# A change to a kernel

A Trainium2 kernel in raw Bass. Each change is traced through the code before it is run; then its result is given, and at the end why.

## The inputs

From the reference program:

~~~python
D_MODEL = 1024
BATCH = 1
SEQ = 256
DEPTH = 1
N_MEM = 256
MIX_WIDTH = D_MODEL
ML_HEADS = 4
ML_WIDTH = MIX_WIDTH // 2
ML_HEAD_DIM = ML_WIDTH // ML_HEADS
ML_CHUNK = 64
ML_CONV = 4
SWA_HEAD_DIM = 64
SWA_WIDTH = MIX_WIDTH - ML_WIDTH
SWA_HEADS = SWA_WIDTH // SWA_HEAD_DIM
SWA_KV_HEADS = SWA_HEADS // 4
SWA_GROUP = SWA_HEADS // SWA_KV_HEADS
SWA_KV_WIDTH = SWA_KV_HEADS * SWA_HEAD_DIM
WINDOW = 128
BLOCK = 128
REL_BUCKETS = 32
REL_MAX_DIST = 128
XA_HEADS = 4
XA_HEAD_DIM = D_MODEL // XA_HEADS
D_FF = 256 * ((8 * D_MODEL // 3 + 255) // 256)
FFN_CONV = 3
ALPHA = (2.0 * DEPTH) ** 0.25
BETA = (8.0 * DEPTH) ** -0.25
EPS = 1e-5
IN_SPLITS = (2 * ML_WIDTH, 3 * ML_WIDTH, 4 * ML_WIDTH, 4 * ML_WIDTH + ML_HEADS, 4 * ML_WIDTH + 2 * ML_HEADS, 4 * ML_WIDTH + 2 * ML_HEADS + SWA_WIDTH, 4 * ML_WIDTH + 2 * ML_HEADS + SWA_WIDTH + SWA_KV_WIDTH)
N_IN = IN_SPLITS[-1] + SWA_KV_WIDTH
f32 = jnp.float32
SC_WIDTH = D_MODEL // 4
SC_GROUPS = 4
SC_KERNEL = 3
def setup_inputs(seed=0):
    out = dict(first_inputs(seed))
    for name, value in second_inputs(seed + 1).items():
        if name != "x":
            out[name + "_2"] = value
    return out
def setup_inputs(seed=0):
    import zlib
    import numpy as np
    out = dict(_drawn_inputs(seed))
    spreads = {}
    factors = {'ml_conv_b': 8.0,
     'ml_i_bias': 42.468,
     'ml_norm_g': 4.99,
     'swa_sinks': 8.0,
     'ffn_conv_b': 5.156,
     'ssm_conv_b_2': 8.0,
     'ssm_d_2': 4.127,
     'ssm_norm_w_2': 5.217}
    for name, (base, spread) in spreads.items():
        noise = np.random.default_rng([zlib.crc32(name.encode()), seed]).standard_normal(out[name].shape)
        drawn = base * np.exp(spread * noise) if base else spread * noise
        out[name] = __import__('jax').numpy.asarray(drawn.astype(out[name].dtype))
    for name, factor in factors.items():
        out[name] = (out[name] * factor).astype(out[name].dtype)
    return out
~~~

## The kernel

This version passes the check below. Parts that the changes do not touch are left out, as marked.

~~~python
from contextlib import ExitStack
import numpy as np
import concourse.bass as bass
from concourse import mybir
F32 = mybir.dt.float32
F32R = mybir.dt.float32r
ALU = mybir.AluOpType
ACT = mybir.ActivationFunctionType
AX = mybir.AxisListType.X
T = 256
ALPHA = 2.0 ** 0.25
LN_EPS = 1e-5
RMS_EPS = 1e-6
BIG = 1e30
HALF = 4
NRAW = 6
NHL = 4
AHEAD = 3
VEC = {}
def _vec_layout():
    at = 0
    for name, n in (("ml_conv_w", 32), ("ml_conv_b", 8), ("ml_norm_g", 4), ("ln1_g", 8), ("ln1_b", 8),
                    ("ln2_g", 8), ("ln2_b", 8), ("ln3_g", 8), ("ln3_b", 8), ("ffn_conv_w", 132),
                    ("ffn_conv_b", 44), ("mod_b", 48), ("g_pre_mix", 8), ("g_post_mix", 8),
                    ("g_pre_ffn", 8), ("g_post_ffn", 8), ("sc_conv_w", 6), ("ssm_conv_w", 24),
                    ("ssm_conv_b", 6), ("ssm_norm_w", 4), ("ssm_d", 4), ("sinks", 8), ("w_if", 64),
                    ("w_dt", 64), ("ib", 1), ("fb", 1), ("dtb", 1), ("alog", 1), ("rel", 128)):
        VEC[name] = at
        at += n
    return at
NV = _vec_layout()
CON = {"ident": 0, "mneg": 128, "mstrict": 256, "tri": 384, "ones": 512, "o128": 640, "o256": 768,
       "o1024": 896}
NC_ = 897
class Queue:
    def __init__(self, sem):
        self.sem, self.n, self.todo, self.seen = sem, 0, [], {}
    def wait(self, *tokens):
        need = {}
        for t in tokens:
            if t is not None:
                k = id(t[0])
                if t[1] > self.seen.get(k, 0) and t[1] > need.get(k, (None, 0))[1]:
                    need[k] = t
        for k, (sem, v) in need.items():
            self.seen[k] = v
            self.todo.append(lambda e, s=sem, v=v: e.wait_ge(s, v))
    def do(self, fn, *tokens, inc=True):
        self.wait(*tokens)
        if not inc:
            self.todo.append(fn)
            return None
        self.n += 1
        self.todo.append(lambda e: fn(e).then_inc(self.sem, 1))
        return (self.sem, self.n)
    def now(self):
        return (self.sem, self.n)
class Bank:
    def __init__(self, ap):
        self.ap, self.free, self.held = ap, [], False
class Banks:
    def __init__(self, banks):
        self.banks, self.i = banks, 0
    def get(self):
        while True:
            b = self.banks[self.i % len(self.banks)]
            self.i += 1
            if not b.held:
                return b
def build(nc, A, out):
    with ExitStack() as ctx:
        def sb(name, cols, dt=F32):
            return ctx.enter_context(nc.sbuf_tensor(name, [128, cols], dt))
        def sem(name):
            return ctx.enter_context(nc.semaphore(name))
        PE, AC, DV, SP, GP = (Queue(sem(n)) for n in ("s_pe", "s_act", "s_dve", "s_sp", "s_pool"))
        con = sb("con", NC_)
        vec = sb("vec", NV)
        raw = sb("raw", NRAW * 1024)
        hir = sb("hir", NHL * 1024, F32R)
        lor = sb("lor", NHL * 1024, F32R)
        X = sb("X", 2048)[:, :].rearrange("p (k t) -> p k t", t=T)
        TE = T + 4
        INHX = sb("INH", 8 * TE, F32R)[:, :].rearrange("p (k t) -> p k t", t=TE)
        INLX = sb("INL", 8 * TE, F32R)[:, :].rearrange("p (k t) -> p k t", t=TE)
        INH, INL = INHX[:, :, 0:T], INLX[:, :, 0:T]
        HIH = sb("HIH", 22 * T, F32R)[:, :].rearrange("p (k t) -> p k t", t=T)
        HIL = sb("HIL", 22 * T, F32R)[:, :].rearrange("p (k t) -> p k t", t=T)
        SQ = sb("SQ", 1024)[:, :].rearrange("p (a n) -> p a n", a=2)
        st = sb("st", 4 * T)[:, :].rearrange("p (a t) -> p a t", t=T)
        FA_N = 60 * 256
        FA = sb("FA", FA_N)
        SMALL = sb("small", 448)
        CB = sb("cb", 1024)
        bk = [Bank(ctx.enter_context(nc.psum_tensor(f"ps{i}", [128, 512], F32))[:, :]) for i in range(8)]
        lin, att = Banks(bk[0:3]), Banks(bk[3:8])
        ROWS = [SQ[:, i // 2, (i % 2) * T:(i % 2 + 1) * T] for i in range(4)] + [st[:, i, :] for i in range(3)]
        at = [0]
        def fa(blocks):
            v = FA[:, at[0] * 256:(at[0] + blocks) * 256]
            at[0] += blocks
            assert at[0] * 256 <= FA_N, at[0]
            return v
        def fat(blocks):
            return fa(blocks).rearrange("p (k t) -> p k t", t=T)
        def C(name, n=128, p=128):
            return con[0:p, CON[name]:CON[name] + n]
        def V(name, i=0, n=1, p=128):
            return vec[0:p, VEC[name] + i:VEC[name] + i + n]
        def act(o, i, f, *w, **kw):
            return AC.do(lambda e: e.activation(o, i, f, **kw), *w)
        def tt(o, a, b, op, *w):
            return DV.do(lambda e: e.tensor_tensor(o, a, b, op), *w)
        def ts(o, a, s1, s2, op0, op1, *w):
            if op1 is None:
                return DV.do(lambda e: e.tensor_scalar(o, a, s1, None, op0), *w)
            return DV.do(lambda e: e.tensor_scalar(o, a, s1, s2, op0, op1), *w)
        def stt(o, a, s, b, op0, op1, *w):
            return DV.do(lambda e: e.scalar_tensor_tensor(out=o, in0=a, scalar=s, in1=b, op0=op0, op1=op1), *w)
        def copy(o, i, *w):
            return DV.do(lambda e: e.tensor_copy(o, i), *w)
        def recip(o, i, *w):
            return DV.do(lambda e: e.reciprocal(o, i), *w)
        def rstd(o, v, eps, *w):
            t = ts(o, v, eps, None, ALU.add, None, *w)
            return t, recip(o, o, act(o, o, ACT.Sqrt, t))
        def mm(o, l, r, *w, start=True, stop=True, inc=False):
            return PE.do(lambda e: e.matmul(o, l, r, start=start, stop=stop, skip_group_check=True), *w, inc=inc)
        def tr(o, i, ident, *w, inc=False):
            return PE.do(lambda e: e.transpose(o, i, ident), *w, inc=inc)
        nsem = [0]
        def dma(o, i, *w, s=None, q=None):
            if s is None:
                nsem[0] += 1
                s = sem(f"s_d{nsem[0]}")
            q = q or SP
            q.wait(*w)
            q.todo.append(lambda e: e.dma_start(o, i).then_inc(s, 16))
            return (s, 16)
        xT = A["xT"].rearrange("(k p) t -> p k t", p=128)
        t_xs = [dma(X[:, k:k + n, :], xT[:, k:k + n, :], q=AC) for k, n in ((0, 2), (2, 2), (4, 4))]
        t_x = t_xs[-1]
        plan = []
        mods = list(range(48))
        def add_mod(n):
            for _ in range(n):
                if mods:
                    g = mods.pop(0)
                    plan.append((("mod", g), A["mod_wT"][g * 128:(g + 1) * 128, :], 0, None))
        def plain(w, c0, k0, n):
            return [(slice(0, 128), slice(0, n), slice(0, 256),
                     w[k0 * 128:(k0 + n) * 128, c0:c0 + 256].rearrange("(k p) c -> p k c", p=128))]
        def add(key, w, c0, kt, mod=0, spread=False):
            for k0 in range(0, kt, HALF):
                n = min(HALF, kt - k0)
                plan.append(((key, k0), plain(w, c0, k0, n), n, True))
                if spread and mod:
                    add_mod(1)
                    mod -= 1
            add_mod(mod)
        def add2(key, w, c0, key1, w1, c1, kt=8, mod=0):
            for k0 in range(0, kt, HALF):
                plan.append(((key, k0), plain(w, c0, k0, HALF), HALF, True))
                plan.append(((key1, k0), plain(w1, c1, k0, HALF), HALF, True))
            add_mod(mod)
        def add_wide(key, w, c0, kt, mod=0):
            for k0 in range(0, kt, 2):
                part = (slice(0, 128), slice(0, 2), slice(0, 512),
                        w[k0 * 128:(k0 + 2) * 128, c0:c0 + 512].rearrange("(k p) c -> p k c", p=128))
                plan.append(((key, k0), [part], 2, "wide"))
            add_mod(mod)
        w_in, w_out, w2 = A["w_in"], A["w_out"], A["w_in_2"]
# ... lines 173 to 243 left out
        hfree = [[] for _ in range(NHL)]
        where = {}
        loaded = [0]
        staged = [0]
        used = [0]
        nhl = [0]
        def rawv(s, kind=True):
            return raw[:, s * 1024:(s + 1) * 1024].rearrange("p (k c) -> p k c", c=512 if kind == "wide" else 256)
        def hlv(tile, s, kind=True):
            return tile[:, s * 1024:(s + 1) * 1024].rearrange("p (k c) -> p k c", c=512 if kind == "wide" else 256)
        def load():
            i = loaded[0]
            loaded[0] += 1
            s = i % NRAW
            if plan[i][3] is None:
                rval[s] += 16
                dma(raw[:, s * 1024:(s + 1) * 1024], plan[i][1], *rfree[s], s=rsem[s])
            for ps, ks, cs, src in plan[i][1] if plan[i][3] is not None else ():
                rval[s] += 16
                dma(rawv(s, plan[i][3])[ps, ks, cs], src, *rfree[s], s=rsem[s])
            where[i] = (s, (rsem[s], rval[s]))
# ... lines 265 to 267 left out
        t_vec = dma(vec[:, :], A["vecs"])
        t_con = dma(con[:, :], A["consts"])
        t_cb = dma(CB[:, :], bass.AP(tensor=A["c"].tensor, offset=0, ap=[[0, 128], [1, 1024]]))
        MOD = SMALL[:, 168:424]
        GM = MOD[:, 72:104]
        def mod_step(g, w, t):
            col = MOD[:, g:g + 1]
            return DV.do(lambda e: e.scalar_tensor_tensor(out=w, in0=w, scalar=1.0, in1=CB[:, :], op0=ALU.mult,
                                                          op1=ALU.mult, accum_out=col), t, t_sc)
        def stage(later=False):
            i = staged[0]
            if i >= len(plan):
                return
            while loaded[0] <= min(i, len(plan) - 1):
                load()
            staged[0] += 1
            key, _, n, kind = plan[i]
            s, t = where[i]
            if kind is None:
                rfree[s] = [mod_step(key[1], raw[:, s * 1024:(s + 1) * 1024], t)]
                return
            src = rawv(s, kind)[:, 0:n, :]
            if kind:
                h = nhl[0] % NHL
                nhl[0] += 1
                hi, lo, fr = hlv(hir, h, kind)[:, 0:n, :], hlv(lor, h, kind)[:, 0:n, :], hfree[h]
                assert fr is not None, "its last reader is not issued yet"
                hfree[h] = None
            else:
                h = None
                hi, lo, fr = HIH[:, key[1]:key[1] + n, :], HIL[:, key[1]:key[1] + n, :], []
            if kind == "pairs":
                for j in range(2):
                    sv = src.rearrange("p k (g j d) -> p k g j d", g=2, j=2)[:, :, :, j, :]
                    hv, lv = (x[:, :, 128 * j:128 * j + 128].rearrange("p k (g d) -> p k g d", g=2) for x in (hi, lo))
                    a = act(hv, sv, ACT.Copy, t, *fr)
                    b = tt(lv, sv, hv.bitcast(F32), ALU.subtract, t, a, *fr)
            else:
                a = act(hi, src, ACT.Copy, t, *fr)
                def low():
                    b = tt(lo, src, hi.bitcast(F32), ALU.subtract, t, a, *fr)
                    rfree[s] = [a, b]
                    where[i] = (h, a, b)
                if later:
                    return low
                return low()
            rfree[s] = [a, b]
            where[i] = (h, a, b)
        def take(key, k0):
            while plan[used[0]][3] is None:
                used[0] += 1
            i = used[0]
            assert plan[i][0] == (key, k0), (plan[i][0], key, k0)
            used[0] += 1
            while staged[0] <= i:
                stage()
            n = sum(1 for p in plan[i + 1:staged[0]] if p[3] is not None)
            while n < AHEAD and staged[0] < len(plan) and (not plan[staged[0]][3] or hfree[nhl[0] % NHL] is not None):
                n += plan[staged[0]][3] is not None
                stage()
            return i
        def weights(key, k0):
            i = take(key, k0)
            h, a, b = where[i]
            kind = plan[i][3]
            return h, hlv(hir, h, kind), hlv(lor, h, kind), a, b
        class Inp:
            def __init__(self, hi, lo):
                self.hi, self.lo, self.tok, self.free = hi, lo, {}, []
            def put(self, k, n, src, *w):
                a = act(self.hi[:, k:k + n, :], src, ACT.Copy, *w, *self.free)
                b = tt(self.lo[:, k:k + n, :], src, self.hi[:, k:k + n, :].bitcast(F32), ALU.subtract,
                       a, *w, *self.free)
                for j in range(k, k + n):
                    self.tok[j] = (a, b)
                return b
        def three(o, lh, ll, rh, rl, start, stop, low=None):
            mm(o, lh, rh, start=start, stop=False)
            a, b = (ll, rh), (lh, rl)
            mm(o, *a, start=False, stop=False)
            PE.wait(low)
            return PE.do(lambda e: e.matmul(o, *b, start=False, stop=stop, skip_group_check=True), inc=stop)
        def run(g):
            while True:
                try:
                    next(g)
                except StopIteration as e:
                    return e.value
        def linears(keys, kt, x, outs=None):
            return run(linears_g(keys, kt, x, outs))
        def linears_g(keys, kt, x, outs=None):
            bs = [lin.get() for _ in keys]
            default = lambda p: [(p[:, 0:256], "f", lambda w, k: w[:, k, 0:128]),
                                 (p[:, 256:512], "f", lambda w, k: w[:, k, 128:256])]
            oo = [(outs or default)(b.ap) for b in bs]
            first = [True] * len(keys)
            done = [None] * len(keys)
            for b in bs:
                PE.wait(*b.free)
            for k0 in range(0, kt, HALF):
                n = min(HALF, kt - k0)
                ws = [weights(key, k0) for key in keys]
                for k in range(n):
                    kk = k0 + k
                    last = kk == kt - 1
                    for c, (h, hi, lo, ta, tb) in enumerate(ws):
                        PE.wait(ta, tb, x.tok[kk][0])
                        if oo[c][0][1] == "t":
# ... lines 376 to 412 left out
        class Late(Inp):
            def __init__(self, hi, lo, n):
                super().__init__(hi, lo)
                self.n, self.ext = n, []
            def put_scaled(self, k, src, g, *w):
                a = act(self.hi[:, k, 0:T], src, ACT.Copy, *w, *self.free, scale=g)
                self.tok[k] = (a, stt(self.lo[:, k, 0:T], src, g, self.hi[:, k, 0:T].bitcast(F32), ALU.mult, ALU.subtract,
                                      a, *w, *self.free))
            def vector(self, i, src, *w):
                h = self.hi[:, :, T + i:T + i + src.shape[2]]
                a = act(h, src, ACT.Copy, *w, *self.free)
                b = tt(self.lo[:, :, T + i:T + i + src.shape[2]], src, h.bitcast(F32), ALU.subtract, a, *w, *self.free)
                self.ext = [a, b]
# ... lines 426 to 451 left out
        def steps_of(g, n):
            for _ in range(n):
                next(g)
        def linear(key, kt, x, outs=None):
            return linears([key], kt, x, outs)[0]
        def linear_g(key, kt, x, outs=None):
            r = yield from linears_g([key], kt, x, outs)
            return r[0]
        def wide2(ap):
            return ap.rearrange("p (b t) -> p b t", t=T)
        xin = Inp(INH, INL)
# ... lines 463 to 466 left out
        def split(name, *w):
            src, hi, lo = vec[:, VEC[name]:VEC[name] + 64], HIH[:, 20, 0:64], HIL[:, 20, 0:64]
            a = act(hi, src, ACT.Copy, t_vec, *w)
            b = tt(lo, src, hi.bitcast(F32), ALU.subtract, a, *w)
            return (*(v.rearrange("p (k c) -> p k c", c=8) for v in (hi, lo)), (a, b))
        def conv2(o, ps, K, wname, bname, nb, i, *w):
            wv = lambda j, b: V(wname, j * nb + i + b)
            t = [None, None]
            for b in range(2):
                p = ps[:, b * T:(b + 1) * T]
                t[b] = act(o[:, b, :], p, ACT.Identity, *w, scale=wv(K - 1, b), bias=V(bname, i + b))
            t = [t[1], t[1]]
            for s in range(1, K):
                for b in range(2):
                    p = ps[:, b * T:(b + 1) * T]
                    t[b] = stt(o[:, b, s:T], p[:, 0:T - s], wv(K - 1 - s, b), o[:, b, s:T],
                               ALU.mult, ALU.add, t[b])
            return t
        KC = fat(8)
        VC = fa(8).rearrange("p (m c) -> p m c", m=2)
        base = at[0]
        QK = fat(8)
        VM = fa(4).rearrange("p (m c) -> p m c", m=2)
        OG = fat(4)
        SQT = fat(4)
        SKV = fat(2)
        SVT = SKV[:, 1, :].rearrange("p (m c) -> p m c", m=2)
        BI = fat(8)
        tmp0 = at[0]
        UC = SMALL[:, 0:8].rearrange("p (m h) -> p m h", m=2)
        def bias_table():
# ... lines 498 to 504 left out
            sv = nc.dram_tensor("toeplitz", [16, 8, 384], F32).ap()
# ... lines 506 to 556 left out
            def o_gate(c):
                b, t = yield from linear_g(("o", c), 8, xin)
                got["o", c] = act(OG[:, 2 * c:2 * c + 2, :], wide2(b.ap), ACT.Sigmoid, t)
                b.free = [got["o", c]]
                yield
# ... lines 562 to 591 left out
        def ml_arena():
            return fa(3).rearrange("p (h n) -> p h n", h=2), fat(2), fat(2)
# ... lines 594 to 602 left out
        EC = SMALL[:, 152:160].rearrange("p (h m) -> p h m", m=2)
        t_em = act(EC, b.ap[:, 8:16].rearrange("p (m h) -> p h m", m=2), ACT.Exp, t, t_uc, scale=-1.0)
        b.free = [t_uc, t_em]
        def across(cols, dg, *w):
            t = tt(dg.rearrange("p h (m n) -> p (h m) n", m=2), C("ident").unsqueeze(1).to_broadcast([128, 4, 128]),
                   cols.unsqueeze(2).to_broadcast([128, 4, 128]), ALU.mult, *w)
            yield 1
            b = att.get()
            return b, mm(b.ap, C("ones"), dg.rearrange("p h t -> p (h t)"), t, *b.free, inc=True)
        def mlstm(hp):
            AR, EM, DN = ml_arenas[hp]
# ... lines 614 to 643 left out
            bd, bn = att.get(), att.get()
            PE.wait(tS, t_v, *bd.free)
            n3 = wide2(bn.ap)
            one = con[:, CON["ones"]:CON["ones"] + 1]
# ... lines 648 to 691 left out
        def swa(gg, at0, fr, bo):
            at[0] = at0
            LG = fa(6).rearrange("p (j n) -> p j n", j=4)
            PT = fa(6).rearrange("p (x j q) -> p x j q", x=3, j=4)
            SM = SMALL[:, 8 + 80 * gg:40 + 80 * gg]
            mx, nm, rs, es = (SM[:, 8 * i:8 * i + 8].rearrange("p (n j) -> p n j", n=2) for i in range(4))
            P = slice(64 * gg, 64 * gg + 64)
# ... lines 699 to 750 left out
        def swa_end(bo):
            for n in range(2):
                tq = copy(SQT[:, :, n * 128:(n + 1) * 128], bo[n].ap.rearrange("p (j q) -> p j q", j=4), got["att", 0], got["att", 1])
                bo[n].free, bo[n].held = [tq], False
            mix.put(4, 4, SQT, tq)
        def rotate(gens, filler):
            gens = list(gens)
            while gens:
                for g in list(gens):
                    n = next(g, None)
                    if n is None:
                        gens.remove(g)
                    for _ in range(n or 0):
                        next(filler, None)
# ... lines 765 to 774 left out
        def resid(c, b, t, alpha=ALPHA):
            xc = X[:, 2 * c:2 * c + 2, :]
            t = stt(xc, xc, alpha, wide2(b.ap), ALU.mult, ALU.add, t, t_x)
            b.free = [t]
            return t
# ... lines 780 to 782 left out
        XS_SUM = st[:, 0:2, :]
        DG = st[:, 2:4, :].rearrange("p a (m n) -> p a m n", m=2)
        SN = SMALL[:, 424:436]
        o1024 = con[:, CON["o1024"]:CON["o1024"] + 1]
        def preload(fn):
            act(SN[0:1, 11:12], con[0:1, CON["ones"]:CON["ones"] + 1], fn, t_con)
        def part(a, q, i, *w):
            b, n = stb["b"].ap, stb["n"]
            for which, v in ((0, a), (1, q)):
                if v is None:
                    continue
                PE.wait(w[which])
                for m in range(2):
                    col = (2 * which + m) * n + i
                    t = mm(b[:, col:col + 1], v[:, m * 128:(m + 1) * 128], o1024, inc=m == 1)
            return t
        def open_stats(n):
            stb["b"], stb["n"] = att.get(), n
            PE.wait(t_con, *stb["b"].free)
# ... lines 802 to 816 left out
                    def early():
                        open_stats(2)
                        sqf[0] = sumf[0] = [part(st[:, 0, :] if mean else None, SQ[:, 0, 0:T], 0, tm, tq)]
# ... lines 820 to 829 left out
        def diag(v, i):
            return tt(DG[:, i, :, :], C("ident").unsqueeze(1).to_broadcast([128, 2, 128]),
                      v.unsqueeze(2).to_broadcast([128, 2, 128]), ALU.mult, DV.now(), t_con, *dgf[i])
        def spread(v, i):
            t = diag(v, i)
            b = att.get()
            t = mm(b.ap[:, 0:T], C("ones"), DG[:, i, :, :].rearrange("p m n -> p (m n)"), t, *b.free, inc=True)
            dgf[i] = [t]
            return b, t
# ... lines 839 to 863 left out
        UNITS = ((0, 1), (1, 1), (2, 2), (4, 2), (6, 2))
        def over(ap, n):
            return ap.unsqueeze(1).to_broadcast([128, n, T])
        def apply(bm, br, src, dst, gcol, bcol, inp, *w, dfree=None, square=None, ready=None):
            br, tr_ = br
            pend, held, fin = None, [], {}
# ... lines 870 to 916 left out
        def layer_norm(gn, bn, inp, t, square=None):
            bm, br = finish(True, LN_EPS, t)
            xs = lambda k, n: X[:, k:k + n, :]
            return apply(bm, br, xs, xs, lambda k: V(gn, k), lambda k: V(bn, k), inp, square=square)
# ... lines 921 to 925 left out
        x1.free = [PE.now()]
        layer_norm("ln1_g", "ln1_b", x1, t)
        at[0] = base
        QC = fat(8)
        PX = fa(4).rearrange("p (s n m) -> p s n m", s=2, n=2)
        PY = fa(4).rearrange("p (s m q) -> p s m q", s=2, m=2)
        SX = SMALL[:, 40:168]
        ph = [PE.now(), DV.now(), AC.now()]
# ... lines 934 to 940 left out
        oc.free = [PE.now()]
        OCF = fat(8)
# ... lines 943 to 998 left out
        x2.free = [PE.now()]
        layer_norm("ln2_g", "ln2_b", x2, t)
        FR = SMALL[:, 328:424]
        GG, BG, G2, GBN, CST = FR[:, 0:8], FR[:, 8:16], FR[:, 16:24], FR[:, 24:32], FR[:, 32:35]
        MV = FR[:, 36:42].rearrange("p (k j) -> p k j", j=3)
        CH = FR[:, 42:66]
        ones1 = con[:, CON["ones"]:CON["ones"] + 1]
        g3, b3 = V("ln3_g", n=8), V("ln3_b", n=8)
        def norm3_sums():
            stt(G2, g3, 1.0 / 1024, g3, ALU.mult, ALU.mult)
            stt(GBN, g3, 1.0 / 1024, b3, ALU.mult, ALU.mult)
            DV.do(lambda e: e.memset(MV, 1.0 / 1024))
            copy(MV[:, :, 1], G2[:, 6:8], DV.now())
            copy(MV[:, :, 2], GBN[:, 6:8])
            stt(CH[:, 0:8], b3, 1.0 / 1024, b3, ALU.mult, ALU.mult)
            DV.do(lambda e: e.tensor_reduce(CST[:, 0:1], G2, AX, ALU.add), DV.now())
            DV.do(lambda e: e.tensor_reduce(CST[:, 1:2], GBN, AX, ALU.add))
            return DV.do(lambda e: e.tensor_reduce(CST[:, 2:3], CH[:, 0:8], AX, ALU.add))
        at[0] = base
        NG = 3
        GA = [fat(2) for _ in range(NG)]
        GB = [fat(2) for _ in range(NG)]
        gfree = [[PE.now(), DV.now(), AC.now()] for _ in range(NG)]
        hid = Inp(HIH, HIL)
        hid.free = [PE.now()]
        two = linears([("up", 0), ("up", 11)], 8, x2)
        late = None
        def hid_mul(c, tgl, tc):
            return c, tt(GA[c % NG], GA[c % NG], GB[c % NG], ALU.mult, tgl, *tc)
        def hid_put(c, t):
            gfree[c % NG] = [hid.put(2 * c, 2, GA[c % NG], t)]
# ... lines 1030 to 1048 left out
        def fold():
            if sqp["fold"]:
                p, h = sqp["fold"]
                if p == 0:
                    open_stats(4)
                v = SQ[:, p % 2, 0:T]
                t = tt(v, v, SQ[:, p % 2, T:2 * T], ALU.add, h)
                sqp["t"] = part(None, v, p, None, t)
                sqf[p % 2] = [sqp["t"]]
                sqp["fold"] = None
        sqp = {"fold": None}
        def mod_bias(a, b):
            return tt(MOD[:, a:b], MOD[:, a:b], V("mod_b", a, b - a), ALU.add, DV.now())
        t_gm = stt(GM[:, 0:8], MOD[:, 8:16], 1.0, V("g_pre_mix", n=8), ALU.add, ALU.mult, mod_bias(0, 16))
# ... lines 1063 to 1065 left out
        xg.free = [PE.now()]
# ... lines 1067 to 1071 left out
        QGA, QGT = fat(2), fat(2)
        HB = fat(8)
        HF = fat(4)
        D2 = fa(1)
        ph = [PE.now(), DV.now(), AC.now()]
# ... lines 1077 to 1079 left out
        def col(m, j, n, lhs, rhs, first, last):
            return mm(Y3[:, m, j:j + n], lhs[:, m * 128:(m + 1) * 128], rhs, start=first, stop=last, inc=last)
        t_q = t_m = t_a = t_g = None
        def early_sums():
            PE.wait(*sb3.free, t_q, t_m, t_s, t_a, t_con)
            for m in range(2):
                col(m, 0, 1, st[:, 0, :], o1024, m == 0, False)
                col(m, 1, 1, A1, ones1, False, False)
                col(m, 2, 1, A2, ones1, False, False)
                col(m, 3, 1, SQ[:, 0, 0:T], o1024, False, False)
                col(m, 4, 1, QGA[:, 0, :], o1024, False, False)
# ... lines 1091 to 1126 left out
        def sums():
            PE.wait(x3_)
            for m in range(2):
                for i in range(2):
                    col(m, 0, 3, X[:, 6 + i, :], MV[:, i, :], False, False)
            PE.wait(q3, g3_)
            for m in range(2):
                for i in range(2):
                    col(m, 3, 1, SQ[:, 1, i * T:(i + 1) * T], o1024, False, False)
                    t = col(m, 4, 1, QGT[:, i, :], o1024, False, i == 1)
            sqf[0] = sqf[1] = sumf[0] = [t]
            return t
        def rows3(t):
            y = CH[:, 0:10].rearrange("p (m j) -> p m j", j=5)
            m_, q_, b_, e_, p_ = (y[:, :, j] for j in range(5))
            mm2, r, r2, s0 = (CH[:, 10 + 2 * i:12 + 2 * i] for i in range(4))
            a = copy(y, Y3, t)
            sb3.free, sb3.held = [a], False
            a = tt(mm2, m_, m_, ALU.mult, a)
            a = stt(e_, e_, LN_EPS, mm2, ALU.add, ALU.subtract, a)
            a = ts(e_, e_, LN_EPS, None, ALU.max, None, a)
            a = act(s0, e_, ACT.Sqrt, a)
            tm = diag(m_, 0)
            c = tt(q_, q_, m_, ALU.mult)
            c = stt(p_, q_, -2.0, p_, ALU.mult, ALU.add, c)
            c = stt(p_, mm2, CST[:, 0:1], p_, ALU.mult, ALU.add, c)
            d = stt(b_, m_, CST[:, 1:2], b_, ALU.mult, ALU.subtract)
            a = recip(r, s0, a)
            tr_ = diag(r, 1)
            c = tt(p_, p_, r, ALU.mult, a, c)
            c = stt(p_, b_, -2.0, p_, ALU.mult, ALU.add, c, d)
            c = tt(p_, p_, r, ALU.mult, c)
            c = ts(p_, p_, CST[:, 2:3], RMS_EPS, ALU.add, ALU.add, c)
            a = ts(p_, p_, RMS_EPS, None, ALU.max, None, c)
            a = act(s0, p_, ACT.Sqrt, a)
            a = recip(r2, s0, a)
            t2 = tt(D2.rearrange("p (m n) -> p m n", m=2), C("ident").unsqueeze(1).to_broadcast([128, 2, 128]),
                    r2.unsqueeze(2).to_broadcast([128, 2, 128]), ALU.mult, a, *ph)
            return tm, tr_, t2
        MB, RB = st[:, 0, :], st[:, 1, :]
        def rows_out(ts_):
            b = att.get()
            PE.wait(*b.free)
            for i in range(2):
                t = mm(b.ap[:, i * T:(i + 1) * T], C("ones"), DG[:, i, :, :].rearrange("p m n -> p (m n)"), ts_[i], inc=i == 1)
            dgf[0] = dgf[1] = [t]
            t = act(st[:, 0:2, :], wide2(b.ap), ACT.Copy, t)
            b.free = [t]
            return t
        h1 = Inp(HIH[:, 8:16, :], HIL[:, 8:16, :])
        h1.free = [PE.now()]
        wh, wl, tw = split("w_dt", PE.now())
        g = late_g([("q", 2), ("k", 2)], xg)
        steps_of(g, 2)
        t_sum = sums()
        tm, tr_, t_r2 = rows3(t_sum)
        steps_of(g, 2)
        t_rows = rows_out((tm, tr_))
        t_d = []
        def x3_put(c):
            xc, d = X[:, 2 * c:2 * c + 2, :], HB[:, 2 * c:2 * c + 2, :]
            t = tt(d, xc, over(MB, 2), ALU.subtract, t_rows, *ph)
            t = tt(d, d, over(RB, 2), ALU.mult, t)
            t_d.append([act(X[:, k, :], HB[:, k, :], ACT.Identity, t, t_vec, scale=V("ln3_g", k), bias=V("ln3_b", k))
                        for k in (2 * c, 2 * c + 1)][1])
        x3_put(0)
        steps_of(g, 1)
        b2 = att.get()
        b2.held = True
        t_r2 = mm(b2.ap[:, 0:T], C("ones"), D2, t_r2, *b2.free, inc=True)
        R2 = b2.ap[:, 0:T]
        units = run(g)
        def centre(i, unit, dst):
            bs, t = unit
            vs = [FR[:, 66 + 6 * i + 3 * j:69 + 6 * i + 3 * j] for j in range(2)]
            for j, b in enumerate(bs):
                a = copy(vs[j], b.ap[:, T:T + 3], t)
                a = stt(dst[:, j, :], MB, vs[j][:, 0:1], b.ap[:, 0:T], ALU.mult, ALU.subtract, a, t_rows, *ph)
                b.free, b.held = [a], False
            return vs, tt(dst, dst, over(RB, 2), ALU.mult, a)
        def settle(vs, a, dst):
            for j in range(2):
                a = stt(dst[:, j, :], dst[:, j, :], vs[j][:, 1:2], R2, ALU.subtract, ALU.mult, a, t_r2)
                t = act(dst[:, j, :], dst[:, j, :], ACT.Identity, a, scale=-1.0, bias=vs[j][:, 2:3])
            return t
        def h1_put(c):
            k = 2 * c
            d = HB[:, k:k + 2, :]
            a = tt(d, X[:, k:k + 2, :], over(R2, 2), ALU.mult, t_d[c], t_r2)
            for i in range(2):
                h = act(h1.hi[:, k + i, :], HB[:, k + i, :], ACT.Identity, a, t_gm, *h1.free,
                        scale=GM[:, k + i:k + i + 1], bias=MOD[:, k + i:k + i + 1])
            for i in range(2):
                if c < 2:
                    x = act(HB[:, k + i, :], HB[:, k + i, :], ACT.Identity, a, scale=GM[:, k + i:k + i + 1], bias=MOD[:, k + i:k + i + 1])
                else:
                    x = ts(HF[:, k - 4 + i, :], HB[:, k + i, :], GM[:, k + i:k + i + 1], MOD[:, k + i:k + i + 1], ALU.mult, ALU.add,
                           a, *ph)
            return h, x
        def h1_low(c, h, x):
            k = 2 * c
            t = tt(h1.lo[:, k:k + 2, :], HB[:, k:k + 2, :] if c < 2 else HF[:, k - 4:k - 2, :], h1.hi[:, k:k + 2, :].bitcast(F32), ALU.subtract, h, x, *h1.free)
            for i in range(2):
                h1.tok[k + i] = (h, t)
        at[0] = base2 = 0
        Z = fat(4)
        Q2, K2 = fat(2), fat(2)
        V2 = fa(2).rearrange("p (m c) -> p m c", m=2)
        XS = fat(4)
        BCT = fat(2)
        XD = fa(4).rearrange("p (m c) -> p m c", m=2)
        sc_at = at[0]
        SCB, SCC = fat(2), fat(2)
        def ev(name, dst, func=None, got=None):
            b, t = got or linear((name, 2), 8, h1)
            if func is not None:
                t = act(dst, wide2(b.ap), func, t)
            else:
                t = copy(dst, wide2(b.ap), t)
            b.free = [t]
            return t
        x3_put(1)
        p0 = h1_put(0)
        x3_put(2)
        p1 = h1_put(1)
        h1_low(0, *p0)
        x3_put(3)
        p2 = h1_put(2)
        h1_low(1, *p1)
        p3 = h1_put(3)
        h1_low(2, *p2)
        h1_low(3, *p3)
        b, t_v = linear(("v", 2), 8, h1, lambda p: [
            (p[:, 256 * m:256 * m + 256], "t", m, lambda w, k: w[:, k, :]) for m in range(2)])
        cq = [centre(i, units[i], dst) for i, dst in enumerate((Q2, K2))]
        t_v2 = copy(V2, wide2(b.ap), t_v)
        b.free = [t_v2]
        bdt = att.get()
        PE.wait(*bdt.free, *tw)
        for k in range(8):
            PE.wait(*h1.tok[k])
            tdt = three(bdt.ap[0:8, 0:T], wh[:, k, :], wl[:, k, :], h1.hi[:, k, :], h1.lo[:, k, :], k == 0, k == 7)
        t_q2 = settle(*cq[0], Q2)
        t_k2 = settle(*cq[1], K2)
        b2.held, b2.free = False, [DV.now()]
        dt, aa, ee, uu, ac, nac, one = (v[0:8, :] for v in ROWS)
        def dt_chain():
            t = ts(dt, bdt.ap[0:8, 0:T], V("dtb", p=8), None, ALU.add, None, tdt)
            bdt.free = [t]
            t = act(aa, dt, ACT.Abs, t)
            t = act(ee, aa, ACT.Exp, t, scale=-1.0)
            ta = ts(uu, ee, 1.0, None, ALU.add, None, t)
            yield
            tl = act(aa, uu, ACT.Ln, ta)
            tb = stt(ee, uu, -1.0, ee, ALU.add, ALU.subtract, ta)
            tb2 = recip(uu, uu, tb, tl)
            tb3 = tt(ee, ee, uu, ALU.mult, tb2)
            t = tt(aa, aa, ee, ALU.subtract, tb3, tl)
            t = stt(dt, dt, 0.0, aa, ALU.max, ALU.add, t)
            t_dt = t
            yield
            an = ROWS[3][0:8, 0:1]
            tA = act(an, V("alog", p=8), ACT.Exp, tb3, t_dt)
            t = ts(aa, dt, an, -1.0, ALU.mult, ALU.mult, tA, t_dt)
            to = DV.do(lambda e: e.memset(one, 1.0))
            t_ac = DV.do(lambda e: e.tensor_tensor_scan(ac, one, aa, 0.0, ALU.mult, ALU.add), t, to)
            t_nac = ts(nac, ac, -1.0, None, ALU.mult, None, t_ac)
            yield
            b = att.get()
            PE.wait(*b.free, t_nac, t_dt)
            for x, src in enumerate((dt, nac)):
                for m in range(2):
                    t = tr(b.ap[:, 16 * x + 8 * m:16 * x + 8 * m + 8], src[:, m * 128:(m + 1) * 128], con[0:8, 0:8], inc=(x == 1 and m == 1))
            t_dc = copy(MOD[:, 128:160], b.ap[:, 0:32], t)
            b.free = [t_dc]
            got["dt"] = t_dt, t_ac, t_dc
            yield
        steps = dt_chain()
        next(steps)
        t_xs = []
        silu = None
        for i, (n, dst) in enumerate((("xs0", XS[:, 0:2, :]), ("xs1", XS[:, 2:4, :]), ("bc", BCT))):
            b, t = linear((n, 2), 8, h1)
            tc = conv2(dst, b.ap, 4, "ssm_conv_w", "ssm_conv_b", 6, 2 * i, t)
            b.free = tc
            if silu:
                t_xs.append(silu())
            silu = lambda dst=dst, tc=tc: act(dst, dst, ACT.Silu, *tc)
            if i < 2:
                next(steps)
        ya = Inp(HIH[:, 0:2, :], HIL[:, 0:2, :])
        yb = Inp(HIH[:, 2:4, :], HIL[:, 2:4, :])
        yc = Inp(HIH[:, 4:8, :], HIL[:, 4:8, :])
        b, t = linear(("scc", 2), 8, h1)
        t = copy(SCC, wide2(b.ap), t)
        b.free = [t]
        t_xs.append(silu())
        b, t2_ = linear(("scx", 2), 8, h1)
        t = tt(SCC, SCC, wide2(b.ap), ALU.mult, t, t2_)
        b.free = [t]
        next(steps)
        tcc = [None, None]
        for i in range(2):
            tcc[i] = ts(SCB[:, i, :], SCC[:, i, :], V("sc_conv_w", 2 * 2 + i), None, ALU.mult, None, t)
        for s_ in (1, 2):
            for i in range(2):
                tcc[i] = stt(SCB[:, i, s_:T], SCC[:, i, 0:T - s_], V("sc_conv_w", (2 - s_) * 2 + i), SCB[:, i, s_:T],
                             ALU.mult, ALU.add, tcc[i])
        b, t2_ = linear(("scb", 2), 8, h1)
        t = tt(SCB, SCB, wide2(b.ap), ALU.mult, *tcc, t2_)
        b.free = [t]
        t_ya = ya.put(0, 2, SCB, t)
        t_dt, t_ac, t_dc = got["dt"]
        t_z = []
        for i in range(2):
            t_z.append(ev(f"z{i}", Z[:, 2 * i:2 * i + 2, :], func=ACT.Silu))
        GLS = fat(16)
        t_gl = {}
        t_br = {}
        def gates():
            def gate(c):
                b, t = yield from linear_g(("gl", c), 8, h1)
                dst = GLS[:, 2 * c:2 * c + 2, :] if c < 8 else GLC[:, 2 * c - 16:2 * c - 14, :]
                t_gl[c] = act(dst, wide2(b.ap), ACT.Sigmoid, t, *ph)
                b.free = [t_gl[c]]
                yield
            def branch(key, c, x, g):
                b, t = yield from linear_g((key, c), 2, x)
                dst = GLS[:, 2 * g:2 * g + 2, :]
                t_br[g] = tt(dst, dst, wide2(b.ap), ALU.mult, t, t_gl[g])
                b.free = [t_br[g]]
                yield
# ... lines 1359 to 1370 left out
        ZT = fa(3).rearrange("p (h n) -> p h n", h=2)
        LK = fa(3).rearrange("p (h n) -> p h n", h=2)
        LM = fa(3).rearrange("p (h n) -> p h n", h=2)
        GLC = fat(8)
        def sbreak():
            fr = []
            ms = C("mstrict").unsqueeze(1).to_broadcast([128, 2, 128])
            for hp in range(2):
                b0 = [att.get(), att.get()]
                for h in range(2):
                    P = slice(64 * h, 64 * h + 64)
# ... lines 1382 to 1411 left out
                bo = att.get()
                PE.wait(*bo.free, t, t_v2)
                for h in range(2):
                    P = slice(64 * h, 64 * h + 64)
# ... lines 1416 to 1424 left out
        CBS = fa(2)[:, 0:384]
        mn = C("mneg").unsqueeze(1).to_broadcast([128, 2, 128])
        def ssm_values():
            for m in range(2):
                b = att.get()
                PE.wait(*b.free, *t_xs)
                for k in range(4):
                    t = tr(b.ap[:, k * 128:(k + 1) * 128], XS[:, k, m * 128:(m + 1) * 128], C("ident"), inc=k == 3)
                t_xd = tt(XD[:, m, :].rearrange("p (h d) -> p h d", h=8), b.ap.rearrange("p (h d) -> p h d", h=8),
                          MOD[:, 128 + 8 * m:136 + 8 * m].unsqueeze(2).to_broadcast([128, 8, 64]), ALU.mult, t, t_dc)
                b.free = [t_xd]
            got["xd"] = t_xd
            yield 1
        def ssm_scores(gi, *w):
            P = slice(64 * gi, 64 * gi + 64)
            b = att.get()
            PE.wait(*b.free)
            mm(b.ap[:, 0:256], BCT[P, 0, 0:128], BCT[P, 1, :])
            t = mm(b.ap[:, 256:384], BCT[P, 0, 128:256], BCT[P, 1, 128:256], inc=True)
            got["cb", gi] = copy(CBS, b.ap[:, 0:384], t, *w)
            b.free = [got["cb", gi]]
# ... lines 1446 to 1489 left out
        def ssm_first():
            yield from ssm_values()
            ssm_scores(0)
            yield from ssm_pair(0, 0, AR0, 2, t_ya)
            yield from ssm_pair(0, 1, AR0, 2, got["pair", 0, 0][1])
            yield from ssm_norm(0)
# ... lines 1496 to 1504 left out
        for c in range(4):
            SGC = GLC[:, 2 * c:2 * c + 2, :]
# ... lines 1507 to 1515 left out
        MO = fat(8)
        mof = [PE.now(), DV.now(), AC.now()]
        def post(key, kt, inp, gi, waits, last):
            two = linears([(key, 0), (key, 1)], kt, inp) if kt == 8 else []
            for c in range(4):
                b, t = two[c] if c < len(two) else linear((key, c), kt, inp)
                ts_ = stats(c, wide2(b.ap), t, False)
                for i in range(2):
                    k = 2 * c + i
                    tm_ = act(MO[:, k, :], b.ap[:, i * T:(i + 1) * T], ACT.Copy, t, t_gm, *waits, scale=GM[:, gi + k:gi + k + 1])
                b.free = [tm_]
            _, (br, t) = finish(False, RMS_EPS, ts_)
# ... lines 1528 to 1544 left out
        def pre_norm(gi, si, inp, t):
            _, br = finish(False, RMS_EPS, t)
            for fn in sqp.pop("rest", ()):
                fn()
            apply(None, br, lambda k, n: X[:, k:k + n, :], lambda k, n: HB[:, k % 4:k % 4 + n, :],
                  lambda k: GM[:, gi + k:gi + k + 1], lambda k: MOD[:, si + k:si + k + 1], inp, t_gm, dfree=hb_free, ready=t_x3)
        t_md = mod_bias(16, 40)
        stt(GM[:, 8:16], MOD[:, 32:40], 1.0, V("g_pre_ffn", n=8), ALU.add, ALU.mult, t_md)
        t_gm = tt(GM[:, 16:24], MOD[:, 16:24], V("g_post_mix", n=8), ALU.mult, t_md)
        o = post("wo", 8, mg, 16, mof, False)
        h2 = Inp(INH, INL)
        h2.free = [PE.now()]
        HB = MO[:, 0:4, :]
# ... lines 1558 to 1562 left out
        GT = [fat(2) for _ in range(NG)]
        gfree = [[DV.now(), AC.now()] for _ in range(NG)]
        hd = Inp(HIH, HIL)
        hd.free = [PE.now()]
# ... lines 1567 to 1579 left out
        t_gm = tt(GM[:, 24:32], MOD[:, 40:48], V("g_post_ffn", n=8), ALU.mult, mod_bias(40, 48))
# ... lines 1581 to 1585 left out
        def _(e):
            for f in SP.todo:
                f(e)
        @block.tensor
        def _(e):
            for f in PE.todo:
                f(e)
        @block.gpsimd
        def _(e):
            for f in GP.todo:
                f(e)
        @block.scalar
        def _(e):
            for f in AC.todo:
                f(e)
        @block.vector
        def _(e):
            for f in DV.todo:
                f(e)
def _consts():
    c = np.zeros((128, NC_), np.float32)
    i = np.arange(128)
    c[:, 0:128] = np.eye(128)
    c[:, 128:256] = np.where(i[None, :] < i[:, None], BIG, 0.0)
    c[:, 256:384] = i[None, :] > i[:, None]
    c[:, 384:512] = i[:, None] > i[None, :]
    c[:, 512:640] = 1.0
    c[:, 640:768] = 1.0 / 128
    c[:, 768:896] = 1.0 / 256
    c[:, 896] = 1.0 / 1024
    return c
def _buckets():
    c = np.zeros((40, 384), np.float32)
    d = 255 - np.arange(384)
    n = np.maximum(d, 0)
    nf = np.maximum(n, 1).astype(np.float32)
    large = 16 + (np.log(nf / np.float32(16)) / np.float32(np.log(8.0)) * np.float32(16)).astype(np.int32)
    bucket = np.where(n < 16, n, np.minimum(large, 31))
    ok = (d >= 0) & (d < 128)
    c[0:32] = (bucket[None, :] == np.arange(32)[:, None]) & ok[None, :]
    c[32:40] = np.where(ok, 0.0, -BIG)[None, :]
    return c
def _vecs(a):
    v = np.zeros((128, NV), np.float32)
    def cols(name, x):
        x = np.asarray(x).reshape(-1, 128).T
        v[:, VEC[name]:VEC[name] + x.shape[1]] = x
# ... lines 1633 to 1649 left out
    v[0:32, VEC["rel"]:VEC["rel"] + 128] = np.tile(np.asarray(a["rel_bias"]), (1, 16))
    return v
def kernel(**inputs):
# ... lines 1653 to 1664 left out
    aps = {k: nc.dram_tensor(f"in_{k}", v.shape, mybir.dt.from_np(v.dtype), kind="ExternalInput").ap()
           for k, v in arrays.items()}
    out = nc.dram_tensor("out_T", (1024, 256), F32, kind="ExternalOutput").ap()
# ... lines 1668 to 1671 left out
~~~

## The check

Each version is built for the chip and then run in the instruction-level simulator with its race detector on. The run must end, and the outputs must be finite and agree with the reference within bounds. A version can fail by a data race, a semaphore race, a deadlock, NaN or inf, wrong values, a read of memory that it has not written, or a refusal by the build. The simulator fills memory that was never written with NaN and refuses most reads of bytes that still belong to an earlier tile.

## Change 1, to the kernel above

~~~diff
--- before.py
+++ after.py
@@ -119,6 +119,8 @@
             return DV.do(lambda e: e.scalar_tensor_tensor(out=o, in0=a, scalar=s, in1=b, op0=op0, op1=op1), *w)
         def copy(o, i, *w):
             return DV.do(lambda e: e.tensor_copy(o, i), *w)
+        def ptt(o, a, b, op, *w):
+            return GP.do(lambda e: e.tensor_tensor(o, a, b, op), *w)
         def recip(o, i, *w):
             return DV.do(lambda e: e.reciprocal(o, i), *w)
         def rstd(o, v, eps, *w):
@@ -313,6 +315,7 @@
                 return low()
             rfree[s] = [a, b]
             where[i] = (h, a, b)
+        ahead, lows = [AHEAD], []
         def take(key, k0):
             while plan[used[0]][3] is None:
                 used[0] += 1
@@ -322,9 +325,9 @@
             while staged[0] <= i:
                 stage()
             n = sum(1 for p in plan[i + 1:staged[0]] if p[3] is not None)
-            while n < AHEAD and staged[0] < len(plan) and (not plan[staged[0]][3] or hfree[nhl[0] % NHL] is not None):
+            while n < ahead[0] and staged[0] < len(plan) and (not plan[staged[0]][3] or hfree[nhl[0] % NHL] is not None):
                 n += plan[staged[0]][3] is not None
-                stage()
+                lows.append(stage(ahead[0] < AHEAD))
             return i
         def weights(key, k0):
             i = take(key, k0)
@@ -1182,15 +1185,22 @@
         tm, tr_, t_r2 = rows3(t_sum)
         steps_of(g, 2)
         t_rows = rows_out((tm, tr_))
-        t_d = []
-        def x3_put(c):
+        t_d = {}
+        def x3_norm(c, f):
             xc, d = X[:, 2 * c:2 * c + 2, :], HB[:, 2 * c:2 * c + 2, :]
-            t = tt(d, xc, over(MB, 2), ALU.subtract, t_rows, *ph)
-            t = tt(d, d, over(RB, 2), ALU.mult, t)
-            t_d.append([act(X[:, k, :], HB[:, k, :], ACT.Identity, t, t_vec, scale=V("ln3_g", k), bias=V("ln3_b", k))
-                        for k in (2 * c, 2 * c + 1)][1])
-        x3_put(0)
+            t_d[c] = f(d, d, over(RB, 2), ALU.mult, f(d, xc, over(MB, 2), ALU.subtract, t_rows, *ph))
+        def x3_affine(c):
+            for k in (2 * c, 2 * c + 1):
+                a = act(X[:, k, :], HB[:, k, :], ACT.Identity, t_d[c], t_vec, scale=V("ln3_g", k), bias=V("ln3_b", k))
+            t_d[c] = a
+        x3_norm(0, tt)
+        x3_norm(2, ptt)
+        x3_affine(0)
+        x3_norm(1, tt)
+        x3_norm(3, ptt)
+        ahead[0], n_low = 1, len(lows)
         steps_of(g, 1)
+        v_low, = lows[n_low:]
         b2 = att.get()
         b2.held = True
         t_r2 = mm(b2.ap[:, 0:T], C("ones"), D2, t_r2, *b2.free, inc=True)
@@ -1209,23 +1219,22 @@
                 a = stt(dst[:, j, :], dst[:, j, :], vs[j][:, 1:2], R2, ALU.subtract, ALU.mult, a, t_r2)
                 t = act(dst[:, j, :], dst[:, j, :], ACT.Identity, a, scale=-1.0, bias=vs[j][:, 2:3])
             return t
-        def h1_put(c):
+        t_h = {}
+        def h1_scale(c):
             k = 2 * c
-            d = HB[:, k:k + 2, :]
-            a = tt(d, X[:, k:k + 2, :], over(R2, 2), ALU.mult, t_d[c], t_r2)
-            for i in range(2):
-                h = act(h1.hi[:, k + i, :], HB[:, k + i, :], ACT.Identity, a, t_gm, *h1.free,
-                        scale=GM[:, k + i:k + i + 1], bias=MOD[:, k + i:k + i + 1])
-            for i in range(2):
-                if c < 2:
-                    x = act(HB[:, k + i, :], HB[:, k + i, :], ACT.Identity, a, scale=GM[:, k + i:k + i + 1], bias=MOD[:, k + i:k + i + 1])
-                else:
-                    x = ts(HF[:, k - 4 + i, :], HB[:, k + i, :], GM[:, k + i:k + i + 1], MOD[:, k + i:k + i + 1], ALU.mult, ALU.add,
-                           a, *ph)
-            return h, x
+            t_h[c] = tt(HB[:, k:k + 2, :], X[:, k:k + 2, :], over(R2, 2), ALU.mult, t_d[c], t_r2)
+        def h1_high(c):
+            for k in (2 * c, 2 * c + 1):
+                h = act(h1.hi[:, k, :], HB[:, k, :], ACT.Identity, t_h[c], t_gm, *h1.free, scale=GM[:, k:k + 1], bias=MOD[:, k:k + 1])
+            return h
+        def h1_full(c):
+            for k in (2 * c, 2 * c + 1):
+                x = ts(HF[:, k % 4, :], HB[:, k, :], GM[:, k:k + 1], MOD[:, k:k + 1], ALU.mult, ALU.add, t_h[c], t_gm, *ph, *hff[c % 2])
+            return x
         def h1_low(c, h, x):
             k = 2 * c
-            t = tt(h1.lo[:, k:k + 2, :], HB[:, k:k + 2, :] if c < 2 else HF[:, k - 4:k - 2, :], h1.hi[:, k:k + 2, :].bitcast(F32), ALU.subtract, h, x, *h1.free)
+            t = tt(h1.lo[:, k:k + 2, :], HF[:, k % 4:k % 4 + 2, :], h1.hi[:, k:k + 2, :].bitcast(F32), ALU.subtract, h, x, *h1.free)
+            hff[c % 2] = [t]
             for i in range(2):
                 h1.tok[k + i] = (h, t)
         at[0] = base2 = 0
@@ -1245,36 +1254,53 @@
                 t = copy(dst, wide2(b.ap), t)
             b.free = [t]
             return t
-        x3_put(1)
-        p0 = h1_put(0)
-        x3_put(2)
-        p1 = h1_put(1)
-        h1_low(0, *p0)
-        x3_put(3)
-        p2 = h1_put(2)
-        h1_low(1, *p1)
-        p3 = h1_put(3)
-        h1_low(2, *p2)
-        h1_low(3, *p3)
+        hff = [[], []]
+        h1_scale(0)
+        hi0 = h1_high(0)
+        f0 = h1_full(0)
+        v_low()
+        x3_affine(1)
+        h1_low(0, hi0, f0)
+        x3_affine(2)
+        h1_scale(1)
+        hi1 = h1_high(1)
+        f1 = h1_full(1)
+        h1_low(1, hi1, f1)
+        v_low = stage(True)
+        x3_affine(3)
+        h1_scale(2)
+        v_low()
+        hi2 = h1_high(2)
+        f2 = h1_full(2)
+        h1_low(2, hi2, f2)
+        h1_scale(3)
+        hi3 = h1_high(3)
+        f3 = h1_full(3)
+        h1_low(3, hi3, f3)
+        ahead[0] = AHEAD
         b, t_v = linear(("v", 2), 8, h1, lambda p: [
             (p[:, 256 * m:256 * m + 256], "t", m, lambda w, k: w[:, k, :]) for m in range(2)])
-        cq = [centre(i, units[i], dst) for i, dst in enumerate((Q2, K2))]
-        t_v2 = copy(V2, wide2(b.ap), t_v)
-        b.free = [t_v2]
         bdt = att.get()
         PE.wait(*bdt.free, *tw)
         for k in range(8):
             PE.wait(*h1.tok[k])
             tdt = three(bdt.ap[0:8, 0:T], wh[:, k, :], wl[:, k, :], h1.hi[:, k, :], h1.lo[:, k, :], k == 0, k == 7)
+        xsb = [linear_g((n, 2), 8, h1) for n in ("xs0", "xs1", "bc", "scc")]
+        t_v2 = copy(V2, wide2(b.ap), t_v)
+        b.free = [t_v2]
+        next(xsb[0])
+        cq = [centre(i, units[i], dst) for i, dst in enumerate((Q2, K2))]
         t_q2 = settle(*cq[0], Q2)
         t_k2 = settle(*cq[1], K2)
         b2.held, b2.free = False, [DV.now()]
         dt, aa, ee, uu, ac, nac, one = (v[0:8, :] for v in ROWS)
+        an = FR[0:8, 90:91]
         def dt_chain():
             t = ts(dt, bdt.ap[0:8, 0:T], V("dtb", p=8), None, ALU.add, None, tdt)
             bdt.free = [t]
             t = act(aa, dt, ACT.Abs, t)
             t = act(ee, aa, ACT.Exp, t, scale=-1.0)
+            tA = act(an, V("alog", p=8), ACT.Exp, t_vec)
             ta = ts(uu, ee, 1.0, None, ALU.add, None, t)
             yield
             tl = act(aa, uu, ACT.Ln, ta)
@@ -1285,8 +1311,6 @@
             t = stt(dt, dt, 0.0, aa, ALU.max, ALU.add, t)
             t_dt = t
             yield
-            an = ROWS[3][0:8, 0:1]
-            tA = act(an, V("alog", p=8), ACT.Exp, tb3, t_dt)
             t = ts(aa, dt, an, -1.0, ALU.mult, ALU.mult, tA, t_dt)
             to = DV.do(lambda e: e.memset(one, 1.0))
             t_ac = DV.do(lambda e: e.tensor_tensor_scan(ac, one, aa, 0.0, ALU.mult, ALU.add), t, to)
@@ -1306,7 +1330,8 @@
         t_xs = []
         silu = None
         for i, (n, dst) in enumerate((("xs0", XS[:, 0:2, :]), ("xs1", XS[:, 2:4, :]), ("bc", BCT))):
-            b, t = linear((n, 2), 8, h1)
+            b, t = run(xsb[i])
+            next(xsb[i + 1])
             tc = conv2(dst, b.ap, 4, "ssm_conv_w", "ssm_conv_b", 6, 2 * i, t)
             b.free = tc
             if silu:
@@ -1317,7 +1342,7 @@
         ya = Inp(HIH[:, 0:2, :], HIL[:, 0:2, :])
         yb = Inp(HIH[:, 2:4, :], HIL[:, 2:4, :])
         yc = Inp(HIH[:, 4:8, :], HIL[:, 4:8, :])
-        b, t = linear(("scc", 2), 8, h1)
+        b, t = run(xsb[3])
         t = copy(SCC, wide2(b.ap), t)
         b.free = [t]
         t_xs.append(silu())
~~~

### Trace

1. Hunks in order.
 - `ptt`: an elementwise op on queue `GP`, semaphore s_pool.
 - `ahead`, `lows`: `take` stages up to `ahead[0]` blocks and records what `stage` returns.
 - `x3_put` becomes `x3_norm` (DVE or Pool; X, HB, st rows 0 and 1) and `x3_affine` (ACT; HB into X). `ahead[0]` drops to 1 and one deferred low is unpacked.
 - `h1_put` splits into `h1_scale`, `h1_high`, `h1_full`; HF is reused by `k % 4`, guarded by `hff`.
 - A new order of calls, with two deferred lows of "v".
 - The "xs0", "xs1", "bc", "scc" linears become generators started early; `t_v2` moves before `centre`.
 - `an` moves from a SQ row to `FR[0:8, 90:91]`, written in the first dt step.

2. Is the Pool op legal? `f(d, xc, over(MB, 2), ALU.subtract, t_rows, *ph)` has operands X, HB and st, all SBUF tensors. R2, which lies in PSUM, is read only by DVE. The Trainium skill's GPSIMD page warns that consecutive Pool instructions are not a barrier between cores. The outer `f` carries the inner call's token, so the multiply waits on s_pool. `@block.gpsimd` replays `GP.todo`. Legal and ordered.

3. Are Pool's inputs ready? MB and RB are written by the ACT copy in `rows_out`, whose token is `t_rows`. X was last written by DVE; `sums` does `PE.wait(x3_)`, and `t_rows` descends from that through PE, DVE and ACT. The earlier users of HB's bytes are in `ph`. Both Pool norms pass `t_rows, *ph`. Closed.

4. Who touches those bytes next? For c=2, `x3_affine(2)` waits on `t_d[2]`, the Pool token, then overwrites X[4:6] and replaces `t_d[2]` by its ACT token. `h1_scale(2)` waits on that before writing HB[4:6]. c=3 is the same. For c=0 and 1 the chain is DVE, ACT, DVE. Calls run affine 0, scale 0, affine 1, affine 2, scale 1, affine 3, scale 2, scale 3, so every affine precedes its scale. Could `dt_chain` overwrite st rows 0 and 1 (`ac`, `nac`) under Pool's reads? It runs on DVE after `h1_scale(3)`, hence after both Pool norms.

5. HF slots: c=0 uses 0:2, c=1 2:4, c=2 0:2, c=3 2:4. `h1_full(2)` passes `*hff[0]`, the token of `h1_low(0)`; c=3 waits on `h1_low(1)`. `h1_low` waits on `h` (ACT, hi) and `x` (DVE, full). HB is no longer overwritten with the affine result, so `h1_high` and `h1_full` may read it at once. `t_gm` is passed to both. `hff` is bound before the first call. Values are unchanged: lo = scaled value minus rounded hi.

6. Does `v_low, = lows[n_low:]` find exactly one callable? `late_g` and the plan's construction are partly left out. Under a q/k/q/k plan, the four slots hold q0, k0, q4, k4 after the first takes, and q0's slot is unavailable until q0's last reader is issued. In the second half, take(q4) counts k4, so n=1 and nothing is staged. Then take(k4) counts 0 and stages v0 with `stage(True)`: one entry. A "mod" entry lying there would add a `None` and break the unpack; that plan text is not printed, so this remains a limited risk of refusal.

7. Deferred lows. `low` closes over its own i, s, h, a, t and fr. v0's low runs after `f0`, before `stage(True)` stages v4; v4's runs after `h1_scale(2)`. Could raw slot s be reloaded under a pending low? Here `load` runs for index i only when i is staged, and slots repeat after 6; nothing is staged between either defer and its low. Does "v" get read with a stale `where`? `linear(("v", 2), ...)` comes after both lows and after `ahead[0] = AHEAD`. From then on `stage(False)` calls `low()` itself.

8. Generators and lin banks. `bs = [lin.get() ...]` and `PE.wait(*b.free)` run at the first `next`. If the units of `g` hold lin banks, xs0 may land on v's own bank; `b.free = [t_v2]` is set before `next(xsb[0])`, so matmul waits for that copy. Could `lin.get` spin forever because `centre` has not released the units? The v linear just obtained an unheld bank under the same holds, and nothing new is held since. It returns.

9. In the loop, i=0: finish xs0, start xs1, then `conv2` reads xs0's bank. xs0's `free` is stale at that moment, but by then `centre` has set `b.held` to False, so xs1 takes the next of three banks. i=1 starts bc on the third. i=2 starts scc on xs0's bank, whose `b.free = tc` was set at i=0. scx then takes xs1's bank, set at i=1. Index i+1 peaks at 3, in range of four generators. The sequence of takes stays v, xs0, xs1, bc, scc, so `assert plan[i][0] == (key, k0)` sees the old order. The yields are left out, but each generator is finished before the next starts, so no two accumulate in one bank.

10. Deadlock? Every token names an instruction already appended when it is waited on, the deferred lows included. Queues are replayed in append order, so waits point backwards only and no cycle forms. PE may wait for `t_v2` on DVE, which waits for `t_v`, earlier on PE.

11. `t_v2` ahead of `centre`: `centre` reads units whose banks stay held, and MB and RB, which are still intact. `settle` follows, then `b2.held, b2.free = False, [DV.now()]` as R2's last reader passes. bdt: no printed att.get falls between its matmuls and `bdt.free = [t]`.

12. `an` is SMALL column 328+90=418. The neighbours: `vs` uses FR 66 to 77, CH ends at 66, SN starts at 424. It is written by ACT with `t_vec` and read with `tA` by `ts(aa, dt, an, ...)`. `aa` is rewritten only after `t_dt`, its last reader. Printed code has no other user of column 418.

13. `t_d` is now a dict indexed by c; printed uses index it. The later writes of GLS into HB's region, gated on an h1 linear, follow all h1 tokens, which descend from Pool's.

14. Weighing: the riskiest new access is Pool's write of HB[4:8] beside ACT and DVE, closed by `x3_affine` waiting on `t_d[c]`. The remaining doubt is the unpack in step 6, resting on unprinted plan lines, where the printed slot arithmetic gives one entry. No printed line shows a fault, so a pass is the forecast.

Verdict before the run: it passes the check (chance of passing: 82 in 100).

### Result

The version passed the check. It also gave the right result on a Trainium2 chip.

## Why change 1 passed

A near version failed with a data race:

~~~text
PsumBankConflict: PSUM bank conflict (core 0): DVE READ(ps0) and the earlier PE WRITE(ps0) both use PSUM bank 0, partitions 0-31, and nothing orders them: the earlier instruction is PE instruction #3407 and engine DVE is only synchronized with PE instructions through #3335.
Prior Instruction I-4688 :  PE Matmult out=[dt.float32@ps0_set+256:[[512, 128], [1, 256]]] in=[dt.float32r@HIL_set+3840:[[5632, 128], [1, 256]], dt.float32r@hir_set+1920:[[4096, 128], [1, 128]]] start_tensor_calc=False stop_tensor_calc=True tile_size=(128, 128) tile_position=(0, 0)  update:S[s_pe]++1
[cut]
~~~

From that version to this one:

~~~diff
--- before.py
+++ after.py
@@ -1287,8 +1287,8 @@
             tdt = three(bdt.ap[0:8, 0:T], wh[:, k, :], wl[:, k, :], h1.hi[:, k, :], h1.lo[:, k, :], k == 0, k == 7)
         xsb = [linear_g((n, 2), 8, h1) for n in ("xs0", "xs1", "bc", "scc")]
+        t_v2 = copy(V2, wide2(b.ap), t_v)
+        b.free = [t_v2]
         next(xsb[0])
         cq = [centre(i, units[i], dst) for i, dst in enumerate((Q2, K2))]
-        t_v2 = copy(V2, wide2(b.ap), t_v)
-        b.free = [t_v2]
         t_q2 = settle(*cq[0], Q2)
         t_k2 = settle(*cq[1], K2)
~~~

The change moves the start of the "xs0" linear ahead of work that still follows the "v" linear. `linears_g` takes its bank with `lin.get()` and runs `PE.wait(*b.free)` when the generator first runs, so only the tokens already in `b.free` protect the bank. `lin` has three banks, and those held by units are skipped.

In the passing version `b.free = [t_v2]` stands before `next(xsb[0])`. If xs0 gets v's bank, PE waits for the copy into V2. In the near version `next(xsb[0])` came first, so PE waited on whatever list the bank carried before, and `t_v2 = copy(V2, wide2(b.ap), t_v)` read the bank later with only `t_v` to order it.

The message fits. DVE reads ps0 while PE instruction #3407, a matmul writing columns 256 to 511 of ps0, is unordered; DVE is synchronized only through #3335. The message names no Python lines, but its operands and numbers identify both accesses. `HIL_set+3840` is block 15 of HIL, the last k of `h1.lo`, read over 256 columns against 128 weight columns, which is the default layout of `linears_g` and not the "t" layout of "v"; the first such linear on `h1` is xs0. From #3335 to #3407 there are 72 PE instructions, which equals the 24 matmuls of the `bdt` loop plus 48 for xs0 (8 k-tiles, two outputs, three products), so #3335 fits the end of "v", which `t_v` covers. The read is then the `t_v2` copy, and the two moved lines are the only difference. The rule comes from the code, and the message confirms the conflict. The PSUM page says two engines on one bank and quadrant at once raise an error; the near version on a chip was not run.

The trace in hindsight. Step 8 decided it: it named xs0 landing on v's bank and closed it with `b.free = [t_v2]` before `next(xsb[0])`. Step 6 rested on left-out plan lines; the build of this version settles that `v_low, = lows[n_low:]` found one entry. Steps 8 and 9 also rested on left-out parts of `linears_g` and `late_g`: where the yields fall, which banks the units hold. The near version's message shows bank reuse is real, since a PE write and a DVE read met on ps0. Step 14 ranked Pool's write of HB as the riskiest access; the near version's failure points to the bank of step 8 instead.

To carry over. When a generator that claims a rotating PSUM bank is started earlier, check that the bank's `free` list already holds the token of its last reader at the moment the generator first runs, not merely later in the program.
